# A change to a kernel

A Trainium2 kernel in raw Bass. Each change is traced through the code before it is run; then its result is given, and at the end why.

## The inputs

From the reference program:

~~~python
D_MODEL = 1024
BATCH = 1
SEQ = 512
DEPTH = 1
HEAD_DIM = 64
DIL_CONFIGS = ((128, 1), (512, 4), (2048, 16))
N_DIL_GROUPS = 3
DIL_HEADS = 4
DIL_WIDTH = DIL_HEADS * HEAD_DIM
MOBA_HEADS = 8
MOBA_WIDTH = MOBA_HEADS * HEAD_DIM
MOBA_BLOCK = 256
MOBA_TOPK = 3
MOBA_QCHUNK = 16
RMS_EPS = 1e-6
NEG_INF = -1e30
SPLIT_SIZES = (N_DIL_GROUPS * 3 * DIL_WIDTH, DIL_WIDTH, 3 * MOBA_WIDTH, MOBA_WIDTH, D_MODEL, D_MODEL)
IN_COLS = N_DIL_GROUPS * 3 * DIL_WIDTH + DIL_WIDTH + 4 * MOBA_WIDTH + 2 * D_MODEL
kernel_name = 'hybrid_dilated_moba_gated'
_drawn_inputs = setup_inputs
def setup_inputs(seed: int = 0) -> dict:
    key = jax.random.key(seed)
    ks = jax.random.split(key, 8)
    x = jax.random.normal(ks[0], (BATCH, SEQ, D_MODEL), jnp.float32)
    norm_g = 1.0 + 0.05 * jax.random.normal(ks[1], (DEPTH, D_MODEL), jnp.float32)
    w_in = jax.random.normal(ks[2], (DEPTH, D_MODEL, IN_COLS), jnp.float32) * D_MODEL ** -0.5
    b_merge = 0.1 * jax.random.normal(ks[3], (DEPTH, 2 * D_MODEL), jnp.float32)
    w_pa = jax.random.normal(ks[4], (DEPTH, DIL_WIDTH, D_MODEL), jnp.float32) * DIL_WIDTH ** -0.5
    w_pb = jax.random.normal(ks[5], (DEPTH, MOBA_WIDTH, D_MODEL), jnp.float32) * MOBA_WIDTH ** -0.5
    w_out = jax.random.normal(ks[6], (DEPTH, D_MODEL, D_MODEL), jnp.float32) * D_MODEL ** -0.5
    final_g = 1.0 + 0.05 * jax.random.normal(ks[7], (D_MODEL,), jnp.float32)
    return {'x': x, 'norm_g': norm_g, 'w_in': w_in, 'b_merge': b_merge,
            'w_pa': w_pa, 'w_pb': w_pb, 'w_out': w_out, 'final_g': final_g}
def setup_inputs(seed=0):
    import zlib
    import numpy as np
    out = dict(_drawn_inputs(seed))
    spreads = {}
    factors = {'norm_g': 3.942, 'b_merge': 8.0}
    for name, (base, spread) in spreads.items():
        noise = np.random.default_rng([zlib.crc32(name.encode()), seed]).standard_normal(out[name].shape)
        drawn = base * np.exp(spread * noise) if base else spread * noise
        out[name] = jnp.asarray(drawn.astype(out[name].dtype))
    for name, factor in factors.items():
        out[name] = (out[name] * factor).astype(out[name].dtype)
    return out
~~~

## The kernel

This version passes the check below. Parts that the changes do not touch are left out, as marked.

~~~python
from contextlib import ExitStack
import concourse.bass as bass
from concourse import mybir
import numpy as np
F32 = mybir.dt.float32
F32R = mybir.dt.float32r
I32 = mybir.dt.int32
ALU = mybir.AluOpType
ACT = mybir.ActivationFunctionType
AX = mybir.AxisListType
P = 128
SEQ = 512
D = 1024
TT = SEQ // P
KT_D = D // P
HD = 64
HU = 4
UW = HU * HD
EPS = 1e-6
BIG = 1e32
BAND, QUAD, HEX, FULL = range(4)
UNITS = [BAND, QUAD, HEX, FULL, FULL]
NU = len(UNITS)
NH = NU * HU
NDIL = 3
DIL = [1, 4, 16]
C_A = NDIL * 3 * UW
C_ZA = C_A
C_B = C_ZA + UW
C_ZB = C_B + 3 * 2 * UW
C_RA = C_ZB + 2 * UW
C_RB = C_RA + D
def slopes(n):
    return [float(np.float32(2.0 ** (-8.0 * (i + 1) / n))) for i in range(n)]
SLOPE = slopes(NDIL * HU) + slopes(2 * HU)
CHUNKS = []
# ... lines 37 to 43 left out
ND = D // P
for j in range(ND // 2):
    CHUNKS += [("ra", C_RA + 256 * j), ("rb", C_RB + 256 * j), ("y", 256 * j)]
NS = 2 * len(CHUNKS)
OUT_AT = len(CHUNKS) - 3
LOADS = [("w", c) for c in range(OUT_AT)] + [("out", 0), ("out", 1)] + \
        [("w", c) for c in range(OUT_AT, len(CHUNKS))] + [("out", 2), ("out", 3)]
NRAW = 3
WARM = 14
NRING = 4
LOAD_OF = {item: n for n, item in enumerate(LOADS)}
def step_kind(n):
    return CHUNKS[n // 2][0]
def pbank(n):
    return n % 2
def puse(n):
    return sum(1 for m in range(n) if m % 2 == n % 2 and step_kind(m) != "y")
def ysteps(n):
    return sum(1 for m in range(n) if step_kind(m) == "y")
def fills(kind):
    if kind == FULL:
        return [(0, P * (i + 1), [(i, 0, 0, P * (i + 1))]) for i in range(TT)]
    if kind == BAND:
        return [(P, 512, [(0, P, 0, P), (1, 256, 0, 256)]),
                (0, 512, [(2, 0, P, 256), (3, 256, 2 * P, 256)])]
    return [(0, 512, [(i, P * i, P * i, P) for i in range(TT)])]
def prow(kind):
    if kind == FULL:
        return [(P * i * (i + 1) // 2, P * (i + 1)) for i in range(TT)]
    if kind == BAND:
        return [(P, P), (256, 256), (512, 256), (768, 256)]
    return [(P * i, P) for i in range(TT)]
def pfill(kind, f):
    if kind == FULL:
        return P * f * (f + 1) // 2
    return 512 * f
def blocks(kind):
    out = []
    for i, (at, n) in enumerate(prow(kind)):
        for b in range(n // P):
            kt = b if kind == FULL else (i - n // P + 1 + b if kind == BAND else i)
            out.append((i, kt, at + P * b))
    return out
def minima(kind):
    if kind == FULL:
        return [(i, 1, i) for i in range(TT)]
    if kind == BAND:
        return [(0, 1, 0), (1, 1, 0), (2, 2, 1)]
    return [(0, TT, 0)]
class Head:
    pass
HEADS = []
# ... lines 96 to 105 left out
def scores_slot(h):
    return 6 * (h // HU + 1) + h % HU
SCORES = {scores_slot(h): h for h in range(NH)}
TURNS = {scores_slot(h) + 1: h for h in range(NH)}
VALUES = {scores_slot(h) + 2: h for h in range(NH)}
MISC = []
COEF = scores_slot(NDIL * HU - 1) + 3
# ... lines 113 to 115 left out
GATED_A = {NZ0 + 2: 0, NZ0 + 3: 1}
GATED_B = {NZ0 + 3 + c: c for c in range(4)}
GATED = [("a", 0), ("a", 1), ("b", 0), ("b", 1), ("b", 2), ("b", 3)]
assert COEF + 7 < NZ0 + 2
def gated_in(slot):
    return [n for n, (w, c) in enumerate(GATED)
            if (GATED_A if w == "a" else GATED_B).get(slot) == c]
def hybrid_layer_program(nc, x, norm_g, w_in, b_merge, w_pa, w_pb, w_out, final_g, out):
    stats_dram = nc.dram_tensor("stats_by_position", (SEQ, NDIL * 8), F32, kind="Internal").ap()
    top = ExitStack()
    with top:
        def sb(name, shape, dt, stack=top):
            return stack.enter_context(nc.sbuf_tensor(name, shape, dt))
        def sem(name):
            return top.enter_context(nc.semaphore(name))
        raw = sb("raw", [P, NRAW, 2048], F32)
        w_hi = sb("w_hi", [P, NRING, 1024], F32R)
        w_lo = sb("w_lo", [P, NRING, 1024], F32R)
        gat_hi = sb("gat_hi", [P, 6, SEQ], F32R)
        gat_lo = sb("gat_lo", [P, 6, SEQ], F32R)
        fg = sb("fg", [P, D], F32)
        d_full = sb("d_full", [P, 512], F32)
        d_band = sb("d_band", [P, 512], F32)
        d_quad = sb("d_quad", [P, P], F32)
        d_hex = sb("d_hex", [P, P], F32)
        ident = sb("ident", [P, P], F32)
        vecs = sb("vecs", [24, P], F32)
        gb = sb("gb", [P, 24], F32)
        hbias = sb("hbias", [P, 16], F32)
        ss = sb("ss", [P, 16], F32)
        unread = sb("unread", [P, 1], F32)
        var = sb("var", [P, 8], F32)
        rvar = sb("rvar", [P, 8], F32)
        rstd = sb("rstd", [P, 8], F32)
        hstack = ExitStack()
        hT_hi = sb("hT_hi", [P, KT_D, SEQ], F32R, hstack)
        hT_lo = sb("hT_lo", [P, KT_D, SEQ], F32R, hstack)
        xstack = ExitStack()
        xs = sb("xs", [P, TT, D], F32, xstack)
        squares = sb("squares", [P, TT, D], F32, xstack)
        xstack.close()
        astack = ExitStack()
        probs = sb("probs", [P, 2, 1280], F32, astack)
        KTs = sb("KTs", [P, 2, 2, SEQ], F32, astack)
        QTs = sb("QTs", [P, 2, 2, SEQ], F32, astack)
        Vs = sb("Vs", [P, 2, TT, UW], F32, astack)
        probsT = sb("probsT", [P, 2, 1280], F32, astack)
        o_dil = sb("o_dil", [P, NDIL, TT, UW], F32, astack)
        o_full = sb("o_full", [P, TT, 2 * UW], F32, astack)
        zf = sb("zf", [P, 6, SEQ], F32, astack)
        dil_T = sb("dil_T", [P, 2, SEQ], F32, astack)
        stats = sb("stats", [P, TT, NDIL * 8], F32, astack)
        stats3 = sb("stats3", [P, NDIL * TT, NDIL, 8], F32, astack)
# ... lines 169 to 181 left out
        wo_b_lo = sb("wo_b_lo", [P, 3, D], F32R)
        res = sb("res", [P, 2, D], F32)
        gate = sb("gate", [P, 4, SEQ], F32)
        wo_a_hi = sb("wo_a_hi", [P, 5, D], F32R)
        wo_a_lo = sb("wo_a_lo", [P, 5, D], F32R)
        mrg_hi = sb("mrg_hi", [P, ND, SEQ], F32R)
        mrg_lo = sb("mrg_lo", [P, ND, SEQ], F32R)
        ysum = sb("ysum", [P, 2, SEQ], F32)
        ps = top.enter_context(nc.psum_tensor("ps", [P, 8, 512], F32))
        def ybank(n):
            return SB if ysteps(n) % 2 == 0 else TB
        SB, TB, PVB, MB = 2, 4, 6, 7
        OUT_BANKS = [6, 7, 0, 1, 2, 3, 4, 5]
# ... lines 195 to 203 left out
        dve_chain = sem("dve_chain")
        var_ready = sem("var_ready")
        rstd_ready = sem("rstd_ready")
        x_scaled = sem("x_scaled")
        vecs_turned = sem("vecs_turned")
        gb_ready = sem("gb_ready")
        x_turned = sem("x_turned")
        hT_hi_ready = sem("hT_hi_ready")
        hT_lo_ready = sem("hT_lo_ready")
        hi_ready = sem("hi_ready")
        lo_ready = sem("lo_ready")
# ... lines 215 to 227 left out
        valued = sem("valued")
        values_taken = sem("values_taken")
        stats_out = sem("stats_out")
        stats_in = sem("stats_in")
        gdif_ready = sem("gdif_ready")
        gexp_ready = sem("gexp_ready")
        o_scaled = sem("o_scaled")
        dil_gated = sem("dil_gated")
        gated_hi = sem("gated_hi")
        gated_lo = sem("gated_lo")
        y_taken = sem("y_taken")
        merged = sem("merged")
        mrg_hi_ready = sem("mrg_hi_ready")
        mrg_lo_ready = sem("mrg_lo_ready")
        out_ready = sem("out_ready")
        res_in = [sem(f"res_in{i}") for i in range(2)]
        res_added = sem("res_added")
        res_squared = sem("res_squared")
        out_var = sem("out_var")
        out_rstd = sem("out_rstd")
        out_done = sem("out_done")
        stored = [sem(f"stored{i}") for i in range(2)]
        w_in_t = w_in.rearrange("(k p) c -> p k c", p=P)
        w_pa_t = w_pa.rearrange("(k p) c -> p k c", p=P)
        w_pb_t = w_pb.rearrange("(k p) c -> p k c", p=P)
        w_out_t = w_out.rearrange("(k p) c -> p k c", p=P)
        x_t = x.rearrange("b (n p) d -> p (b n) d", p=P)
        out_t = out.rearrange("b (n p) d -> p (b n) d", p=P)
        def raw_waits(item, half=0):
            if item == ("w", 0):
                return first_half_in[half], 16
            n = LOAD_OF[item]
            count = 0
            for m in range(n % NRAW, n + 1, NRAW):
                k, c = LOADS[m]
                count += 0 if m == 0 else 32 if k == "w" and CHUNKS[c][0] == "y" else 16
            return raw_in[n % NRAW], count
        def halves_before(n):
            return (2 * sum(1 for k, _ in LOADS[:n + 1] if k == "w"),
                    2 * sum(1 for k, _ in LOADS[:n + 1] if k == "out"))
        def raw_half(n):
            slot = LOAD_OF[("w", n // 2)] % NRAW
            kt = 6 if step_kind(n) == "y" else KT_D
            return raw[:, slot, 0:kt * 256].rearrange("p (k c) -> p k c", k=kt)[:, :, P * (n % 2):P * (n % 2) + P], kt
        def ring(t, n, kt):
            return t[:, n % NRING, 0:kt * P].rearrange("p (k c) -> p k c", k=kt)
        def raw_out(k):
            return raw[:, LOAD_OF[("out", k // 2)] % NRAW, D * (k % 2):D * (k % 2) + D]
        def wo(part, k):
            a, b = (wo_a_hi, wo_b_hi) if part == "hi" else (wo_a_lo, wo_b_lo)
            return a[:, k, :] if k < 5 else b[:, k - 5, :]
        def pair_ring(t, n):
            at = n // 2 * 2 % NRING
            return t[:, at:at + 2, :]
        def rows_of(kind, t, i):
            if kind in (QUAD, HEX):
                return t.rearrange("p (i r) -> p r i", r=TT)[:, i, :]
            return t[:, P * i:P * i + P]
        def residue_order(kind, t):
            return t if kind in (BAND, FULL) else t.rearrange("p (i r) -> p r i", r=TT)
        def residue_major(kind, t):
            return t if kind in (BAND, FULL) else t.rearrange("p (r i) -> p r i", r=TT)
        def nmin(h, i, n=1):
            if h.unit < NDIL:
                return stats[:, i:i + n, 8 * h.unit + h.local]
            return fmin[:, h.n - NDIL * HU, i:i + n]
        def psum_den(h, i):
            if h.unit < NDIL:
                return stats[:, i, 8 * h.unit + HU + h.local:8 * h.unit + HU + h.local + 1]
            return fsum[:, h.n - NDIL * HU, i:i + 1]
        def turn_taken_wait(eng, fill):
            eng.wait_ge(turn_taken[fill % 2], fill // 2 + 1)
        def proj_taken_wait(eng, n):
            eng.wait_ge(proj_taken[pbank(n)], puse(n) + 1)
        block = top.enter_context(nc.Block())
        @block.sync
        def _(sp):
            for i in range(TT):
                sp.dma_start(xs[:, i, :], x_t[:, i, :]).then_inc(x_in[i], 16)
            for n, (k, c) in enumerate(LOADS):
                if n >= NRAW:
                    ring_n, out_n = halves_before(n - NRAW)
                    sp.wait_ge(hi_ready, ring_n)
                    sp.wait_ge(lo_ready, ring_n)
                    if out_n:
                        sp.wait_ge(wo_hi_ready, out_n)
                        sp.wait_ge(wo_lo_ready, out_n)
                slot, s = raw[:, n % NRAW, :], raw_in[n % NRAW]
                if k == "out":
                    sp.dma_start(slot.rearrange("p (k c) -> p k c", k=2), w_out_t[:, 2 * c:2 * c + 2, :]).then_inc(s, 16)
                elif CHUNKS[c][0] == "y":
                    at = CHUNKS[c][1]
                    dst = slot[:, 0:6 * 256].rearrange("p (k c) -> p k c", k=6)
                    sp.dma_start(dst[:, 0:2, :], w_pa_t[:, :, at:at + 256]).then_inc(s, 16)
                    sp.dma_start(dst[:, 2:6, :], w_pb_t[:, :, at:at + 256]).then_inc(s, 16)
                else:
                    at = CHUNKS[c][1]
                    dst = slot.rearrange("p (k c) -> p k c", k=KT_D)
                    if n == 0:
                        sp.dma_start(dst[:, :, 0:P], w_in_t[:, :, at:at + P]).then_inc(first_half_in[0], 16)
                        sp.dma_start(dst[:, :, P:256], w_in_t[:, :, at + P:at + 256]).then_inc(first_half_in[1], 16)
                    else:
                        sp.dma_start(dst, w_in_t[:, :, at:at + 256]).then_inc(s, 16)
                if n == 3:
                    sp.dma_start(fg[:, :], final_g.partition_broadcast(P)).then_inc(fg_in, 16)
            sp.wait_ge(projected, NS - 2)
            for i in range(2):
                sp.dma_start(res[:, i, :], x_t[:, i, :]).then_inc(res_in[i], 16)
            for i in range(TT):
                sp.wait_ge(out_done, i + 1)
                sp.dma_start(out_t[:, i, :], res[:, i % 2, :]).then_inc(stored[i % 2], 16)
                if i + 2 < TT:
                    sp.wait_ge(stored[i % 2], 16)
                    sp.dma_start(res[:, i % 2, :], x_t[:, i + 2, :]).then_inc(res_in[i % 2], 16)
            for i in range(2):
                sp.wait_ge(stored[i], 32)
        @block.gpsimd
        def _(pool):
            steps = [0]
            def link(ins):
                ins.then_inc(const_step, 1)
                steps[0] += 1
                pool.wait_ge(const_step, steps[0])
            link(nc.gpsimd.memset(ident[:], 0.0))
            nc.gpsimd.affine_select(out=ident[:], in_=ident[:], compare_op=ALU.not_equal, fill=1.0, base=0,
                                    pattern=[[-1, P]], channel_multiplier=1).then_inc(consts_ready, 1)
            pool.wait_ge(consts_ready, 1)
            def lows(n):
                pool.wait_ge(hi_ready, n + 1)
                s, count = raw_waits(("w", n // 2), n % 2)
                pool.wait_ge(s, count)
                if n >= NRING:
                    pool.wait_ge(projected, n - 2)
                src, kt = raw_half(n)
                nc.gpsimd.tensor_tensor(ring(w_lo, n, kt), src, ring(w_hi, n, kt).bitcast(F32),
                                        ALU.subtract).then_inc(lo_ready, 1)
            link(nc.gpsimd.iota(d_full[:], [[-1, 512]], base=384, channel_multiplier=1,
                                allow_small_or_imprecise_dtypes=True))
            link(nc.gpsimd.affine_select(out=d_full[:], in_=d_full[:], compare_op=ALU.is_ge, fill=BIG, base=384,
                                         pattern=[[-1, 512]], channel_multiplier=1))
            band = d_band[:].rearrange("p (a c) -> p a c", a=2)
            link(nc.gpsimd.iota(band, [[0, 2], [-1, 256]], base=P, channel_multiplier=1,
                                allow_small_or_imprecise_dtypes=True))
            link(nc.gpsimd.affine_select(out=band, in_=band, compare_op=ALU.is_ge, fill=BIG, base=P,
                                         pattern=[[0, 2], [-1, 256]], channel_multiplier=1))
            link(nc.gpsimd.affine_select(out=band, in_=band, compare_op=ALU.is_ge, fill=BIG, base=0,
                                         pattern=[[0, 2], [1, 256]], channel_multiplier=-1))
            link(nc.gpsimd.iota(d_quad[:], [[-4, P]], base=0, channel_multiplier=4,
                                allow_small_or_imprecise_dtypes=True))
            link(nc.gpsimd.affine_select(out=d_quad[:], in_=d_quad[:], compare_op=ALU.is_ge, fill=BIG, base=0,
                                         pattern=[[-1, P]], channel_multiplier=1))
            nc.gpsimd.iota(d_hex[:].bitcast(I32), [[-1, P]], base=0, channel_multiplier=1).then_inc(consts_ready, 1)
            pool.wait_ge(consts_ready, 2)
            pool.wait_ge(hi_ready, 1)
            pool.wait_ge(first_half_in[1], 16)
            src, kt = raw_half(1)
            nc.gpsimd.tensor_copy(ring(w_hi, 1, kt), src).then_inc(hi_ready, 1)
            pool.wait_ge(lo_ready, 1)
            for n in range(1, NS):
                lows(n)
        @block.tensor
        def _(pe):
            pe.wait_ge(consts_ready, 1)
            for _ in range(WARM):
                pe.matmul(ps[:, 0, 0:P], ident[:, :], ident[:, :], start=True, stop=True)
            for i in range(TT):
                pe.wait_ge(x_scaled, i + 1)
                for k in range(KT_D):
                    last = pe.transpose(ps[:, k, P * i:P * i + P], xs[:, i, P * k:P * k + P], ident[:, :])
                last.then_inc(x_turned, 1)
                if i == 1:
                    pe.wait_ge(vec_in, 32)
                    pe.transpose(ps[:, 7, SEQ - 24:SEQ], vecs[:, :], ident[0:24, 0:24]).then_inc(vecs_turned, 1)
                if i == 2:
                    pe.wait_ge(gb_ready, 1)
            def weights_wait(n):
                pe.wait_ge(hi_ready, n + 1)
                pe.wait_ge(lo_ready, n + 1)
            def term(out, k, kts, wh, wl, hh, hl):
                pe.matmul(out, wh, hh, start=(k == 0), stop=False)
                pe.matmul(out, wh, hl, start=False, stop=False)
                return pe.matmul(out, wl, hh, start=False, stop=(k == kts - 1))
            def step_pieces(n):
                kind = step_kind(n)
                def start():
                    weights_wait(n)
                    if kind == "v":
                        weights_wait(n // 2 * 2 + 1)
                    if kind == "y":
                        if ysteps(n) == 0:
                            pe.wait_ge(gated_hi, 6)
                            pe.wait_ge(gated_lo, 6)
                            pe.wait_ge(masked, _s)
                            turn_taken_wait(pe, _t - 1)
                            turn_taken_wait(pe, _t - 2)
                        if ysteps(n) >= 2:
                            pe.wait_ge(y_taken, ysteps(n) - 1)
                    elif puse(n):
                        pe.wait_ge(proj_taken[pbank(n)], puse(n))
                def column_tile(k):
                    if n < 2:
                        pe.wait_ge(hT_lo_ready, max(k, n) + 1)
                    last = term(ps[:, pbank(n), :], k, KT_D, ring(w_hi, n, KT_D)[:, k, :],
                                ring(w_lo, n, KT_D)[:, k, :], hT_hi[:, k, :], hT_lo[:, k, :])
                    if k == KT_D - 1:
                        last.then_inc(projected, 1)
                def value_rows(i, ks):
                    kind_u = UNITS[n // 6]
                    t = 2 * (n % 2) + i
                    for k in ks:
                        hh, hl = (rows_of(kind_u, h[:, k, :], t) for h in (hT_hi, hT_lo))
                        wh, wl = (pair_ring(w, n)[:, :, P * k:P * k + P] for w in (w_hi, w_lo))
                        o = ps[:, pbank(n), UW * i:UW * i + UW].rearrange("p (j c) -> p j c", j=2)
                        pe.matmul(o, hh, wh, start=(k == 0), stop=False)
                        pe.matmul(o, hl, wh, start=False, stop=False)
                        last = pe.matmul(o, hh, wl, start=False, stop=(k == KT_D - 1))
                    if i == 1 and ks[-1] == KT_D - 1:
                        last.then_inc(projected, 1)
                def branches(ks):
                    for k in ks:
                        b = k >= 2
                        last = term(ps[:, ybank(n) + b, :], k - 2 * b, 4 if b else 2, ring(w_hi, n, 6)[:, k, :],
                                    ring(w_lo, n, 6)[:, k, :], gat_hi[:, k, :], gat_lo[:, k, :])
                    if ks[-1] == 5:
                        last.then_inc(projected, 1)
                if kind == "v":
                    pieces = [lambda i=i, k=k: value_rows(i, [k, k + 1]) for i in range(2) for k in range(0, KT_D, 2)]
                elif kind == "y":
                    pieces = [lambda k=k: branches([k, k + 1]) for k in range(0, 6, 2)]
                else:
                    pieces = [lambda k=k: column_tile(k) for k in range(KT_D)]
                first = pieces[0]
                pieces[0] = lambda: (start(), first())
                return pieces
            def turn_misc(m, what, at):
                if m:
                    pe.wait_ge(misc_taken, m)
                if what == "a":
                    c, g = at
                    pe.wait_ge(o_scaled, g + 1)
                    src = [o_dil[:, g, t, P * c:P * c + P] for t in range(TT)]
                else:
                    pe.wait_ge(values_taken, NDIL * HU + 2 * at + 2)
                    src = [o_full[:, t, P * at:P * at + P] for t in range(TT)]
                for t in range(TT):
                    last = pe.transpose(ps[:, MB, P * t:P * t + P], src[t], ident[:, :])
                last.then_inc(misc_ready, 1)
            def scores(h, f):
# ... lines 476 to 479 left out
                K, Q = (t[h.part:h.part + HD, u % 2, h.pair, :] for t in (KTs, QTs))
                for f, (_, _, tiles) in [(f, h.fills[f])]:
                    if h.s0 + f >= 2:
                        pe.wait_ge(masked, h.s0 + f - 1)
                    for i, at, k0, nk in tiles:
                        last = pe.matmul(ps[:, SB + (h.s0 + f) % 2, at:at + nk], Q[:, P * i:P * i + P],
                                         K[:, k0:k0 + nk], start=True, stop=True)
                    last.then_inc(scored, 1)
            def turns(h, f):
                for f in [f]:
                    if h.t0 + f >= 2:
                        turn_taken_wait(pe, h.t0 + f - 2)
                    for b, (i, _, at) in enumerate(h.blocks[4 * f:4 * f + 4]):
                        pe.wait_ge(exp_ready, TT * h.n + i + 1)
                        last = pe.transpose(ps[:, TB + (h.t0 + f) % 2, P * b:P * b + P],
                                            probs[:, h.n % 2, at:at + P], ident[:, :])
                    last.then_inc(turned, 1)
# ... lines 497 to 555 left out
        def _(act):
            def highs(n):
                s, count = raw_waits(("w", n // 2), n % 2)
                act.wait_ge(s, count)
                if n == 2:
                    act.wait_ge(hi_ready, 2)
                if n >= NRING:
                    act.wait_ge(projected, n - 2)
                src, kt = raw_half(n)
                nc.scalar.copy(ring(w_hi, n, kt), src).then_inc(hi_ready, 1)
            def wo_highs(k):
                s, count = raw_waits(("out", k // 2))
                act.wait_ge(s, count)
                if k == 0:
                    act.wait_ge(gated_lo, 6)
                    act.wait_ge(gated_hi, 6)
                if k == 5:
                    act.wait_ge(projected, NS - 2)
                nc.scalar.copy(wo("hi", k), raw_out(k)).then_inc(wo_hi_ready, 1)
# ... lines 575 to 578 left out
            for i in range(TT):
                act.wait_ge(x_in[i], 16)
                nc.scalar.activation(squares[:, i, :], xs[:, i, :], ACT.Square,
                                     accum_out=ss[:, i:i + 1]).then_inc(squared, 1)
                act.wait_ge(var_ready, i + 1)
                nc.scalar.activation(rstd[:, i:i + 1], rvar[:, i:i + 1], ACT.Sqrt).then_inc(rstd_ready, 1)
            highs(0)
            act.wait_ge(x_turned, TT)
            act.wait_ge(gb_ready, 1)
            for k in range(KT_D):
                nc.scalar.activation(hT_hi[:, k, :], ps[:, k, :], ACT.Copy,
                                     scale=gb[:, k:k + 1]).then_inc(hT_hi_ready, 1)
            def take_step(n):
                kind = step_kind(n)
                u, j = n // 6, n % 2
                src = ps[:, pbank(n), :]
                if kind in ("q", "v"):
                    act.wait_ge(projected, n + 1)
                    if kind == "q":
# ... lines 598 to 600 left out
                        nc.scalar.activation(residue_major(UNITS[u], dst), residue_order(UNITS[u], src), ACT.Copy,
                                             scale=HD ** -0.5).then_inc(proj_taken[pbank(n)], 1)
                    else:
                        if u >= 2:
# ... lines 605 to 607 left out
                elif kind == "z":
                    act.wait_ge(projected, n + 1)
                    nc.scalar.activation(zf[:, n - NZ0, :], src, ACT.Tanh, scale=0.5).then_inc(z_tanh, 1)
                elif kind in ("ra", "rb"):
                    act.wait_ge(projected, n + 1)
# ... lines 613 to 618 left out
                    nc.scalar.activation(gate[:, 2 * b + j, :], src, ACT.Tanh, scale=0.5,
                                         bias=hbias[:, 8 * b + c:8 * b + c + 1]).then_inc(proj_taken[pbank(n)], 1)
            def take_turns(h):
                for f in range(h.tfills):
                    if (h.t0 + f) % 2 == 0:
                        act.wait_ge(turned, h.t0 + f + 1)
                        if h.n >= 2:
                            act.wait_ge(valued, h.n - 1)
                        n = P * len(h.blocks[4 * f:4 * f + 4])
                        nc.scalar.copy(probsT[:, h.n % 2, 512 * f:512 * f + n],
                                       ps[:, TB, 0:n]).then_inc(turn_taken[0], 1)
            def exps(h):
                for i, (at, n) in enumerate(h.rows):
                    k = [a <= i < a + c for a, c, _ in h.minima].index(True)
                    act.wait_ge(min_ready, h.m0 + k + 1)
                    row = probs[:, h.n % 2, at:at + n]
                    nc.scalar.activation(row, row, ACT.Exp, bias=nmin(h, i), scale=-1.0,
                                         accum_out=psum_den(h, i)).then_inc(exp_ready, 1)
            def by_position(g):
                if DIL[g] == 1:
                    return [(stats_dram.rearrange("(n p) c -> p n c", p=P), slice(0, P))]
                return [(stats_dram.rearrange("(p n) c -> p n c", p=P), slice(0, P))]
            n_out = [0]
            def store_stats(g):
                act.wait_ge(exp_ready, TT * HU * (g + 1))
                for view, part in by_position(g):
                    act.dma_start(view[:, :, 8 * g:8 * g + 8], stats[part, :, 8 * g:8 * g + 8]).then_inc(stats_out, 16)
                    n_out[0] += 1
            def load_stats():
                act.wait_ge(stats_out, 16 * n_out[0])
                for g in range(NDIL):
                    for view, part in by_position(g):
                        dst = stats3[part, TT * g:TT * g + TT, :, :].rearrange("p n g c -> p n (g c)")
                        act.dma_start(dst, view).then_inc(stats_in, 16)
            def merged_high(n):
                d = ysteps(n)
                act.wait_ge(merged, d + 1)
                nc.scalar.copy(mrg_hi[:, d, :], ysum[:, d % 2, :]).then_inc(mrg_hi_ready, 1)
            for s in range(NS):
                if s:
                    take_step(s - 1)
                if s + 2 < NS:
                    highs(s + 2)
                if s and step_kind(s - 1) == "y":
                    merged_high(s - 1)
                if s == 2 * OUT_AT - 3:
                    for k in range(4):
                        wo_highs(k)
                if s >= NS - 2:
                    for k in (4, 5) if s == NS - 2 else (6, 7):
                        wo_highs(k)
                if s - 1 >= 0:
                    for n in gated_in(s - 1):
                        w, c = GATED[n]
                        if w == "a":
                            act.wait_ge(dil_gated, c + 1)
                        else:
                            act.wait_ge(misc_taken, [m[1:] for m in MISC].index(("b", c)) + 1)
                        t = c if w == "a" else 2 + c
                        nc.scalar.copy(gat_hi[:, t, :], zf[:, t, :]).then_inc(gated_hi, 1)
                if s in TURNS:
                    take_turns(HEADS[TURNS[s]])
                for g in range(NDIL):
                    if s == scores_slot(HU * g + 3) + 1:
                        store_stats(g)
                if s == COEF - 1:
                    load_stats()
                if s == COEF:
                    act.wait_ge(gdif_ready, 1)
                    nc.scalar.activation(gexp[:], gdif[:], ACT.Exp).then_inc(gexp_ready, 1)
                if s in SCORES:
                    exps(HEADS[SCORES[s]])
            merged_high(NS - 1)
            for i in range(TT):
                for e in range(2):
                    act.wait_ge(res_added, 2 * i + e + 1)
                    nc.scalar.activation(ps[:, OUT_BANKS[2 * i + e], :], res[:, i % 2, 512 * e:512 * e + 512],
                                         ACT.Square, accum_out=ss[:, 4 + 2 * i + e:5 + 2 * i + e]).then_inc(res_squared, 1)
                act.wait_ge(out_var, i + 1)
                nc.scalar.activation(rstd[:, 4 + i:5 + i], rvar[:, 4 + i:5 + i], ACT.Sqrt).then_inc(out_rstd, 1)
        @block.vector
        def _(dve):
            chain = [0]
            def link(ins):
                ins.then_inc(dve_chain, 1)
                chain[0] += 1
                dve.wait_ge(dve_chain, chain[0])
            def scale_rows(i):
                dve.wait_ge(rstd_ready, i + 1)
                nc.vector.tensor_scalar(xs[:, i, :], xs[:, i, :], rstd[:, i:i + 1], None,
                                        ALU.mult).then_inc(x_scaled, 1)
            for i in range(TT):
                dve.wait_ge(squared, i + 1)
                link(nc.vector.tensor_scalar(var[:, i:i + 1], ss[:, i:i + 1], 1.0 / D, EPS, ALU.mult, ALU.add))
                nc.vector.reciprocal(rvar[:, i:i + 1], var[:, i:i + 1]).then_inc(var_ready, 1)
                if i == 2:
                    dve.wait_ge(vecs_turned, 1)
                    link(nc.vector.tensor_copy(gb[:], ps[:, 7, SEQ - 24:SEQ]))
                    nc.vector.tensor_scalar(hbias[:], gb[:, 8:24], 0.5, None, ALU.mult).then_inc(gb_ready, 1)
                scale_rows(i)
            dve.wait_ge(hi_ready, 1)
            src, kt = raw_half(0)
            nc.vector.tensor_tensor(ring(w_lo, 0, kt), src, ring(w_hi, 0, kt).bitcast(F32),
                                    ALU.subtract).then_inc(lo_ready, 1)
            for k in range(KT_D):
                dve.wait_ge(hT_hi_ready, k + 1)
                nc.vector.scalar_tensor_tensor(out=hT_lo[:, k, :], in0=ps[:, k, :], scalar=gb[:, k:k + 1],
                                               in1=hT_hi[:, k, :].bitcast(F32), op0=ALU.mult,
                                               op1=ALU.subtract).then_inc(hT_lo_ready, 1)
            def wo_lows(k):
                dve.wait_ge(wo_hi_ready, k + 1)
                nc.vector.tensor_tensor(wo("lo", k), raw_out(k), wo("hi", k).bitcast(F32),
                                        ALU.subtract).then_inc(wo_lo_ready, 1)
            def take_step(n):
                kind, u, j = step_kind(n), n // 6, n % 2
                if kind == "k":
                    dve.wait_ge(projected, n + 1)
                    if u >= 2:
                        dve.wait_ge(scored, HEADS[HU * (u - 1)].s0)
                    nc.vector.tensor_copy(residue_major(UNITS[u], KTs[:, u % 2, j, :]),
                                          residue_order(UNITS[u], ps[:, pbank(n), :])).then_inc(proj_taken[pbank(n)], 1)
                elif kind == "z":
                    z = zf[:, n - NZ0, :]
                    dve.wait_ge(z_tanh, n - NZ0 + 1)
                    nc.vector.scalar_tensor_tensor(out=z, in0=z, scalar=1.0, in1=ps[:, pbank(n), :],
                                                   op0=ALU.add, op1=ALU.mult).then_inc(proj_taken[pbank(n)], 1)
            def take_misc(m, what, at):
                dve.wait_ge(misc_ready, m + 1)
                src = ps[:, MB, :]
                if what == "a":
                    c, g = at
                    acc = dil_T[:, c, :]
                    if g == 0:
                        nc.vector.tensor_copy(acc, src).then_inc(misc_taken, 1)
                    else:
                        dve.wait_ge(misc_taken, m)
                        acc = residue_order(g, acc)
                        nc.vector.tensor_tensor(acc, residue_major(g, src), acc, ALU.add).then_inc(misc_taken, 1)
                else:
                    z = zf[:, 2 + at, :]
                    proj_taken_wait(dve, NZ0 + 2 + at)
                    nc.vector.tensor_tensor(z, src, z, ALU.mult).then_inc(misc_taken, 1)
            def gate_dilated(c):
                n = GATED.index(("a", c))
                m = [w == "a" and at == (c, NDIL - 1) for _, w, at in MISC].index(True)
                dve.wait_ge(misc_taken, m + 1)
                proj_taken_wait(dve, NZ0 + c)
                nc.vector.tensor_tensor(zf[:, c, :], dil_T[:, c, :], zf[:, c, :], ALU.mult).then_inc(dil_gated, 1)
            def gated_lows(n):
                w, c = GATED[n]
                t = c if w == "a" else 2 + c
                dve.wait_ge(gated_hi, n + 1)
                nc.vector.tensor_tensor(gat_lo[:, t, :], zf[:, t, :], gat_hi[:, t, :].bitcast(F32),
                                        ALU.subtract).then_inc(gated_lo, 1)
            def take_turns(h):
                for f in range(h.tfills):
                    if (h.t0 + f) % 2 == 1:
                        dve.wait_ge(turned, h.t0 + f + 1)
                        if h.n >= 2:
                            dve.wait_ge(valued, h.n - 1)
                        n = P * len(h.blocks[4 * f:4 * f + 4])
                        nc.vector.tensor_copy(probsT[:, h.n % 2, 512 * f:512 * f + n],
                                              ps[:, TB + 1, 0:n]).then_inc(turn_taken[1], 1)
            def mask_fill(h, f):
                lo, hi, _ = h.fills[f]
# ... lines 784 to 799 left out
            def min_rows(h, k):
                i, n, f = h.minima[k]
                dve.wait_ge(masked, h.s0 + f + 1)
                at, w = h.rows[i]
                src = probs[:, h.n % 2, at:at + n * w].rearrange("p (i c) -> p i c", i=n)
                nc.vector.tensor_reduce(nmin(h, i, n), src, AX.X, ALU.min).then_inc(min_ready, 1)
            def softmax_in(h):
                k = 0
                for f in range(len(h.fills)):
                    mask_fill(h, f)
                    while k < len(h.minima) and h.minima[k][2] < f:
                        min_rows(h, k)
                        k += 1
                while k < len(h.minima):
                    min_rows(h, k)
                    k += 1
            def take_values(h):
# ... lines 817 to 821 left out
                else:
# ... lines 823 to 825 left out
                    nc.vector.tensor_tensor(o_full[:, :, HD * n:HD * n + HD], src,
                                            frec[:, n, :].unsqueeze(2).broadcast_to([P, TT, HD]),
                                            ALU.mult).then_inc(values_taken, 1)
            def coef_begin():
                dve.wait_ge(stats_in, 16 * NDIL)
                m = [stats3[:, :, g, 0:HU] for g in range(NDIL)]
                link(nc.vector.tensor_tensor(gmin[:], m[0], m[1], ALU.min))
                link(nc.vector.tensor_tensor(gmin[:], gmin[:], m[2], ALU.min))
                nc.vector.tensor_tensor(gdif[:], gmin[:].unsqueeze(2).broadcast_to([P, NDIL * TT, NDIL, HU]),
                                        stats3[:, :, :, 0:HU], ALU.subtract).then_inc(gdif_ready, 1)
            def coef_end():
                dve.wait_ge(gexp_ready, 1)
                link(nc.vector.tensor_tensor(gsum[:], gexp[:], stats3[:, :, :, HU:2 * HU], ALU.mult))
                link(nc.vector.tensor_tensor(gtot[:], gsum[:, :, 0, :], gsum[:, :, 1, :], ALU.add))
                link(nc.vector.tensor_tensor(gtot[:], gtot[:], gsum[:, :, 2, :], ALU.add))
                link(nc.vector.reciprocal(grec[:], gtot[:]))
                for g in range(NDIL):
                    r = slice(TT * g, TT * g + TT)
                    last = nc.vector.tensor_tensor(coef[:, r, :], gexp[:, r, g, :], grec[:, r, :], ALU.mult)
                    link(last)
            def scale_group(g):
                dve.wait_ge(values_taken, HU * (g + 1))
                o = o_dil[:, g, :, :].rearrange("p t (h c) -> p (t h) c", c=HD)
                c = coef[:, TT * g:TT * g + TT, :].rearrange("p t h -> p (t h)")
                nc.vector.tensor_tensor(o, o, c.unsqueeze(2).broadcast_to([P, TT * HU, HD]),
                                        ALU.mult).then_inc(o_scaled, 1)
            def merge(n):
                d, j = ysteps(n), n % 2
# ... lines 854 to 861 left out
                g = gate[:, 2 + j, :]
                nc.vector.scalar_tensor_tensor(out=g, in0=g, scalar=1.0, in1=ps[:, ybank(n) + 1, :], op0=ALU.add,
                                               op1=ALU.mult).then_inc(y_taken, 1)
                dve.wait_ge(y_taken, d + 1)
                acc = ysum[:, d % 2, :]
                nc.vector.tensor_tensor(acc, acc, g, ALU.add).then_inc(merged, 1)
                dve.wait_ge(mrg_hi_ready, d + 1)
                nc.vector.tensor_tensor(mrg_lo[:, d, :], acc, mrg_hi[:, d, :].bitcast(F32),
                                        ALU.subtract).then_inc(mrg_lo_ready, 1)
            dve.wait_ge(consts_ready, 2)
            apart = d_hex[:].bitcast(I32)
            link(nc.vector.tensor_scalar(apart, apart, 3, None, ALU.bitwise_and))
            link(nc.vector.tensor_scalar(d_hex[:], apart, 1.0, BIG, ALU.min, ALU.mult))
            link(nc.vector.tensor_tensor(d_hex[:], d_hex[:], d_quad[:], ALU.max))
            for s in range(NS):
                if s:
                    take_step(s - 1)
                if s and step_kind(s - 1) == "y":
                    merge(s - 1)
                if s == 2 * OUT_AT - 3:
                    for k in range(4):
                        wo_lows(k)
                if s >= NS - 2:
                    for k in (4, 5) if s == NS - 2 else (6, 7):
                        wo_lows(k)
                if s == COEF + 1:
# ... lines 888 to 897 left out
                if s in TURNS:
                    take_turns(HEADS[TURNS[s]])
                if s in SCORES:
                    softmax_in(HEADS[SCORES[s]])
                if s in GATED_A:
                    gate_dilated(GATED_A[s])
                for n in gated_in(s - 1):
                    gated_lows(n)
            merge(NS - 1)
            dve.wait_ge(fg_in, 16)
            for i in range(TT):
                dve.wait_ge(res_in[i % 2], 16 * (i // 2 + 1))
                r = res[:, i % 2, :]
                for e in range(2):
                    half = r[:, 512 * e:512 * e + 512]
                    dve.wait_ge(out_ready, 2 * i + e + 1)
                    nc.vector.scalar_tensor_tensor(out=half, in0=ps[:, OUT_BANKS[2 * i + e], :], scalar=0.25,
                                                   in1=half, op0=ALU.mult, op1=ALU.add).then_inc(res_added, 1)
                dve.wait_ge(res_squared, 2 * i + 2)
                a = 4 + 2 * i
                link(nc.vector.tensor_tensor(var[:, 4 + i:5 + i], ss[:, a:a + 1], ss[:, a + 1:a + 2], ALU.add))
                link(nc.vector.tensor_scalar(var[:, 4 + i:5 + i], var[:, 4 + i:5 + i], 1.0 / D, EPS,
                                             ALU.mult, ALU.add))
                nc.vector.reciprocal(rvar[:, 4 + i:5 + i], var[:, 4 + i:5 + i]).then_inc(out_var, 1)
                dve.wait_ge(out_rstd, i + 1)
                nc.vector.scalar_tensor_tensor(out=r, in0=r, scalar=rstd[:, 4 + i:5 + i], in1=fg[:], op0=ALU.mult,
                                               op1=ALU.mult).then_inc(out_done, 1)
_INS = ["x", "norm_g", "w_in", "b_merge", "w_pa", "w_pb", "w_out", "final_g"]
_FLAT = {"w_in", "w_pa", "w_pb", "w_out"}
def kernel(**inputs):
    import concourse.bacc as bacc
    from concourse.bass_utils import run_bass_kernel_spmd
    nc = bacc.Bacc("TRN2", target_bir_lowering=False, num_devices=1)
    arrays, args = {}, []
    for name in _INS:
        a = np.ascontiguousarray(inputs[name])
        if name in _FLAT:
            a = a.reshape(a.shape[1:])
        arrays[f"in_{name}"] = a
        args.append(nc.dram_tensor(f"in_{name}", a.shape, mybir.dt.from_np(a.dtype), kind="ExternalInput").ap())
    out = nc.dram_tensor("out_0", (1, SEQ, D), F32, kind="ExternalOutput").ap()
    hybrid_layer_program(nc, *args, out)
    r = run_bass_kernel_spmd(nc, [arrays], core_ids=[0])
    return r.results[0]["out_0"]
~~~

## The check

Each version is built for the chip and then run in the instruction-level simulator with its race detector on. The run must end, and the outputs must be finite and agree with the reference within bounds. A version can fail by a data race, a semaphore race, a deadlock, NaN or inf, wrong values, a read of memory that it has not written, or a refusal by the build. The simulator fills memory that was never written with NaN and refuses most reads of bytes that still belong to an earlier tile.

## Change 1, to the kernel above

~~~diff
--- before.py
+++ after.py
@@ -403,10 +403,14 @@
             def weights_wait(n):
                 pe.wait_ge(hi_ready, n + 1)
                 pe.wait_ge(lo_ready, n + 1)
-            def term(out, k, kts, wh, wl, hh, hl):
+            def term(out, k, kts, wh, wl, hh, hl, hh_count=0):
+                if hh_count:
+                    pe.wait_ge(hT_hi_ready, hh_count)
                 pe.matmul(out, wh, hh, start=(k == 0), stop=False)
-                pe.matmul(out, wh, hl, start=False, stop=False)
-                return pe.matmul(out, wl, hh, start=False, stop=(k == kts - 1))
+                pe.matmul(out, wl, hh, start=False, stop=False)
+                if hh_count:
+                    pe.wait_ge(hT_lo_ready, hh_count)
+                return pe.matmul(out, wh, hl, start=False, stop=(k == kts - 1))
             def step_pieces(n):
                 kind = step_kind(n)
                 def start():
@@ -425,10 +429,13 @@
                     elif puse(n):
                         pe.wait_ge(proj_taken[pbank(n)], puse(n))
                 def column_tile(k):
-                    if n < 2:
-                        pe.wait_ge(hT_lo_ready, max(k, n) + 1)
+                    if n == 1 and k == 0:
+                        pe.wait_ge(hT_lo_ready, 2)
+                    if n == 0 and k == 0:
+                        pe.wait_ge(hT_lo_ready, 1)
                     last = term(ps[:, pbank(n), :], k, KT_D, ring(w_hi, n, KT_D)[:, k, :],
-                                ring(w_lo, n, KT_D)[:, k, :], hT_hi[:, k, :], hT_lo[:, k, :])
+                                ring(w_lo, n, KT_D)[:, k, :], hT_hi[:, k, :], hT_lo[:, k, :],
+                                hh_count=k + 1 if n == 0 else 0)
                     if k == KT_D - 1:
                         last.then_inc(projected, 1)
                 def value_rows(i, ks):
@@ -711,11 +718,11 @@
                 dve.wait_ge(squared, i + 1)
                 link(nc.vector.tensor_scalar(var[:, i:i + 1], ss[:, i:i + 1], 1.0 / D, EPS, ALU.mult, ALU.add))
                 nc.vector.reciprocal(rvar[:, i:i + 1], var[:, i:i + 1]).then_inc(var_ready, 1)
+                scale_rows(i)
                 if i == 2:
                     dve.wait_ge(vecs_turned, 1)
                     link(nc.vector.tensor_copy(gb[:], ps[:, 7, SEQ - 24:SEQ]))
                     nc.vector.tensor_scalar(hbias[:], gb[:, 8:24], 0.5, None, ALU.mult).then_inc(gb_ready, 1)
-                scale_rows(i)
             dve.wait_ge(hi_ready, 1)
             src, kt = raw_half(0)
             nc.vector.tensor_tensor(ring(w_lo, 0, kt), src, ring(w_hi, 0, kt).bitcast(F32),
~~~

### Trace

1. The hunks, in diff order.
 - `term`: new `hh_count=0`, optional waits on `hT_hi_ready` and `hT_lo_ready`, and the last two products change places. It writes the `ps` bank passed in as `out`.
 - `column_tile`: the wait `max(k, n) + 1` for n < 2 becomes a wait of 2 at (n=1, k=0) and of 1 at (n=0, k=0), and step 0 passes `hh_count=k + 1`. Banks 0 and 1.
 - DVE opening loop: `scale_rows(i)` moves above the `i == 2` block. It touches `xs`, `x_scaled`, `vecs_turned`, `gb`, `hbias`, `gb_ready` and bank 7 of `ps`.

2. `term`: does the reorder damage an accumulation group? At k=0 the first product is still `wh, hh` with `start=True`. The second has start and stop False, and the last carries `stop=(k == kts - 1)`. For a column tile k runs 0..7 with kts 8, so stop falls at k=7. For a y step, branch a has kts 2 and k = 0,1, and branch b uses `k - 2 * b` = 0..3 with kts 4. Both open once and close once. The returned instruction is still the last one, and `projected` is attached to it. The Trainium skill's TensorE page states that matmuls complete in program order, so the increment still covers the group. The sum contains the same three products; only the fp32 order of additions moves. `branches` does not pass `hh_count`, so it adds no wait. This closes.

3. Operand readiness in step 0. `start()` runs before the first piece and waits `hi_ready` ≥ 1 and `lo_ready` ≥ 1, which cover `w_hi` slot 0 and `w_lo` slot 0. At k=0, `hT_lo_ready` ≥ 1, then `hT_hi_ready` ≥ 1 before reading `hT_hi[:, 0, :]`, then `hT_lo_ready` ≥ 1 before `hT_lo[:, 0, :]`. At k=4 the counts are 5 and 5; at k=7 they are 8 and 8. ACT is the only incrementer of `hT_hi_ready` and DVE of `hT_lo_ready`, each in k order, so a count of k+1 names chunk k. All reads follow their writers.

4. May step 0 overwrite bank 0 while chunk 0 is still read from it? ACT reads `ps[:, 0, :]` for `hT_hi[0]`, and DVE reads it for `hT_lo[0]` after `hT_hi_ready` ≥ 1. The new explicit wait `hT_lo_ready` ≥ 1 at (0, 0) precedes the `start=True` matmul, and DVE's first increment follows both reads. The early `hT_hi` product at k ≥ 1 writes bank 0 while ACT and DVE work on banks k ≥ 1, which are other banks. This closes.

5. Step 1 writes bank 1, whose readers end at `hT_lo_ready` = 2; the wait of 2 at k=0 covers that. For k = 1..7 no wait remains inside step 1. If step 0's pieces come first, its k=7 piece has already waited for 8. The piece scheduler is in lines 497 to 555, which are left out, but a step-1 piece before step 0's is not shown anywhere. No fault can be shown here from the printed lines.

6. DVE loop, i = 0 and 1: the order is var, reciprocal, `scale_rows`, unchanged. `scale_rows(i)` waits `rstd_ready` ≥ i+1, which ACT raises after `var_ready` ≥ i+1; that increment sits before the moved line. No cycle.

7. DVE, i = 2, new order: `scale_rows(2)` raises `x_scaled` to 3, then `dve.wait_ge(vecs_turned, 1)`, then `tensor_copy(gb[:], ps[:, 7, SEQ - 24:SEQ])`, which reads bank 7, columns 488..511, then `hbias` and `gb_ready` = 1. Is there a deadlock? PE raises `vecs_turned` in its i=1 trip, needing `x_scaled` ≥ 2 and `vec_in` ≥ 32. PE waits `gb_ready` after its i=2 transposes, and DVE reaches that without further help from PE. No deadlock.

8. What may PE do while the `gb` copy reads bank 7? In trip i=2 PE runs `pe.wait_ge(x_scaled, 3)`, then transposes k = 0..7 into `ps[:, k, 256:384]`. The k=7 one writes bank 7, columns 256..383, on 128 partitions. Only afterwards comes `if i == 2: pe.wait_ge(gb_ready, 1)`. So that wait protects trip 3, which writes columns 384..511 and would destroy the vector columns themselves, but not trip 2.

9. What ordered trip 2 before the change? The copy was wrapped in `link`, so DVE waited for its completion before issuing `scale_rows(2)`; `x_scaled` = 3 therefore implied that the bank 7 read was over. With the move, `x_scaled` = 3 comes before the copy is issued. PE's other waits in this stretch are `x_scaled` and `vec_in`, neither raised after the copy. In the other direction, the copy waits only on `vecs_turned` = 1, raised before trip 2. Neither access is ordered with the other.

10. Do disjoint columns excuse it? The bytes differ (256..383 against 488..511), so no value is overwritten. The Trainium skill's PSUM page says that a TensorE write and a VectorE read of one bank × quadrant collide whatever the columns, that the hardware does not arbitrate, and that reads can return wrong data; it asks for guarding by bank × quadrant. Both accesses span all four quadrants of bank 7.

11. Could timing save it? The seven transposes into banks 0..6 precede the one into bank 7, and the copy is short, so an actual overlap may be rare: it needs a late `vecs_turned` or a slow DVE. A detector that judges by ordering would still report it; one judging by simultaneous access might not.

12. The rest of the move: `gb` and `hbias` are complete behind `link` and `gb_ready` before ACT's scaled copies, which wait `gb_ready` ≥ 1. DVE's own later `gb` reads follow the linked copy. Trip 3 on PE waits for `gb_ready`, so the vector columns survive.

13. Weighing: the matmul reorder and its waits close. The one fault is the bank 7 pair, PE's trip-2 transpose against DVE's `gb` copy, unordered on every schedule. The expected report is a PSUM bank conflict; the residual doubt is whether disjoint columns without overlap in time are reported.

Verdict before the run: it fails with a data race (chance of passing: 17 in 100).

### Result

The version failed with a data race.

~~~text
PsumBankConflict: PSUM bank conflict (core 0): PE WRITE(ps) and the earlier DVE READ(ps) both use PSUM bank 7, partitions 0-31, and nothing orders them: the earlier instruction is DVE instruction #10 and engine PE is only synchronized with DVE instructions through #9.
Prior Instruction I-4012 : DVE TensorCopy wait:S[vecs_turned]>=1 out=[dt.float32@gb_set:[[24, 128], [1, 24]]] in=[dt.float32@ps_set+4072:[[4096, 128], [1, 24]]]  update:S[dve_chain]++1
Current Instruction I-497 :  PE Matmult out=[dt.float32@ps_set+3840:[[4096, 128], [1, 128]]] in=[dt.float32@ident_set:[[128, 128], [1, 128]], dt.float32@xs_set+2944:[[4096, 128], [1, 128]]] start_tensor_calc=True stop_tensor_calc=True is_transpose=True tile_size=(128, 128) tile_position=(0, 0)  update:S[x_turned]++1
~~~

## Trying a fix

Step 9 found it: DVE's TensorCopy (element 4072, bank 7 column 488) and PE's trip-2, k = 7 transpose (element 3840, column 256) have no order once `scale_rows(2)` leads. PE must wait for `gb_ready` before that transpose; waiting there keeps the move.

~~~diff
--- before.py
+++ after.py
@@ -394,4 +394,6 @@
                 pe.wait_ge(x_scaled, i + 1)
                 for k in range(KT_D):
+                    if i == 2 and k == KT_D - 1:
+                        pe.wait_ge(gb_ready, 1)
                     last = pe.transpose(ps[:, k, P * i:P * i + P], xs[:, i, P * k:P * k + P], ident[:, :])
                 last.then_inc(x_turned, 1)
@@ -399,6 +401,4 @@
                     pe.wait_ge(vec_in, 32)
                     pe.transpose(ps[:, 7, SEQ - 24:SEQ], vecs[:, :], ident[0:24, 0:24]).then_inc(vecs_turned, 1)
-                if i == 2:
-                    pe.wait_ge(gb_ready, 1)
             def weights_wait(n):
                 pe.wait_ge(hi_ready, n + 1)
~~~

`gb_ready` follows the linked copy, so its wait orders the bank 7 read before the trip-2 write, and before trip 3. DVE reaches it needing only `vecs_turned` from trip 1, so there is no cycle. Banks 0 to 6 still start early. The remaining risk is a fault hidden behind this one in step 1, whose per-chunk waits are gone and whose piece scheduler is left out; likely step 0 runs first. Chance of passing: 92 in 100.

The patched version passed the check.

The pass confirms that the early `gb_ready` wait orders bank 7 without a cycle; the patched version was not run on a chip. It cures the fault and keeps the moved `scale_rows(i)`. It gives up the overlap of trip 2's last transpose with the `gb` copy and `hbias`. The forecast's "needing only `vecs_turned`" holds for PE alone: DVE also needs ACT's `squared` and `rstd_ready`. The forecast's remark on step 1 guessed at left-out lines.

## Why change 1 failed

In the passing kernel the `gb` copy sat in `link`, which waits for completion, ahead of `scale_rows(2)`. So `x_scaled` = 3 also told PE that the bank 7 read was over. The deciding rule, bank × quadrant whatever the columns, comes from the Trainium skill's PSUM page.

On a chip an overlap in time raises `PSUM_COLLISION` and can corrupt the read; how often it would occur was not run.

The trace in hindsight. Steps 8 to 10 decided it, and they hold. The result settles the doubt of steps 11 and 13: the checker reports a pair that nothing orders, disjoint columns included. Step 11's remark that overlap may be rare was a guess about timing, not run. Step 5 rested on the left-out lines 497 to 555; the failing run did not settle it, and the patched version, which keeps step 1's reduced waits, passed the check.

To carry over. When an instruction that signals another engine is moved above a linked PSUM read, check whether its semaphore was also what told the TensorE that the read had finished. Compare by bank and quadrant, not by columns.
